# A change to a kernel

A Trainium2 kernel in Tile. Each change is traced through the code before it is run; then its result is given, and at the end why.

## The inputs

From the reference program:

~~~python
D_MODEL = 1024
BATCH = 1
SEQ = 1024
DEPTH = 1
DEC_BATCH = 8
DEC_SEQ = 1
PAST_LEN = 8192
PAGE_SIZE = 128
N_M_HEADS = 4
M_HEAD_DIM = D_MODEL // N_M_HEADS
M_WIDTH = N_M_HEADS * M_HEAD_DIM
CHUNK = 64
POOL_WINDOWS = (2, 4, 8, 16)
N_POOL_GROUPS = len(POOL_WINDOWS)
POOL_GROUP_DIM = D_MODEL // N_POOL_GROUPS
POOL_WIDTH = N_POOL_GROUPS * POOL_GROUP_DIM
POOL_BUF = max(POOL_WINDOWS) - 1
N_MEM = 256
N_X_HEADS = 4
X_HEAD_DIM = D_MODEL // N_X_HEADS
X_WIDTH = N_X_HEADS * X_HEAD_DIM
D_FF = ((8 * D_MODEL // 3 + 127) // 128) * 128
CONV_WIDTH = 3
N_BRANCH = 3
ALPHA = (2.0 * DEPTH) ** 0.25
BETA = (8.0 * DEPTH) ** -0.25
LN_EPS = 1e-5
NEG = -1e30
IN_SPLITS = (M_WIDTH, M_WIDTH, M_WIDTH, M_WIDTH, N_M_HEADS, N_M_HEADS, POOL_WIDTH, X_WIDTH, N_BRANCH * D_MODEL)
IN_WIDTH = sum(IN_SPLITS)
IN_OFFSETS = tuple(int(v) for v in np.cumsum(IN_SPLITS)[:-1])
F_GATE_OFF = 4 * M_WIDTH + N_M_HEADS
kernel_name = "hybrid_mlstm_pool_memxattn_step"
~~~

The reference program's inputs, by name, type and shape:

~~~text
x_prompt: float32 [1, 1024, 1024]
mem_prompt: float32 [1, 256, 1024]
x_sample: float32 [8, 1, 1024]
cache_mem_k: float32 [1, 8, 256, 4, 256]
cache_mem_v: float32 [1, 8, 256, 4, 256]
state_C: float32 [1, 8, 4, 256, 256]
state_n: float32 [1, 8, 4, 256]
state_m: float32 [1, 8, 4]
state_pool: float32 [1, 8, 15, 1024]
state_conv: float32 [1, 8, 2, 5632]
ln_in_g: float32 [1024]
ln_in_b: float32 [1024]
w_in: float32 [1, 1024, 9224]
b_in: float32 [1, 9224]
mh_g: float32 [1, 1024]
w_m_out: float32 [1, 1024, 1024]
w_pool: float32 [1, 4, 256, 256]
pool_scale: float32 [1, 1024]
w_mem_kv: float32 [1, 1024, 2048]
w_x_out: float32 [1, 1024, 1024]
w_o: float32 [1, 1024, 1024]
ln1_g: float32 [1, 1024]
ln1_b: float32 [1, 1024]
w_up: float32 [1, 1024, 5632]
conv_w: float32 [1, 3, 5632]
conv_b: float32 [1, 5632]
w_down: float32 [1, 2816, 1024]
ln2_g: float32 [1, 1024]
ln2_b: float32 [1, 1024]
~~~

## The kernel

This version passes the check below. Parts that the changes do not touch are left out, as marked.

~~~python
from contextlib import ExitStack
import concourse.bass as bass
import concourse.tile as tile
from concourse import mybir
from concourse.masks import make_identity
from concourse._compat import with_exitstack
F32 = mybir.dt.float32
F32R = mybir.dt.float32r
AF = mybir.ActivationFunctionType
OP = mybir.AluOpType
AX = mybir.AxisListType
D = 1024
# ... lines 13 to 70 left out
        while any(self.step(i) is not None for i in range(len(self.lanes))):
            pass
class Split:
    def __init__(self, src, nk, w):
        self.src, self.nk, self.w, self.raw, self.hi, self.pool, self.tile = src, nk, w, None, None, False, None
        self.early = False
class Unit:
    def __init__(self, split, col, nk, mov, evac, chunks=CHUNKS, m=128, ratio=1.0, before=None,
                 ahead=None, after=None, need=None):
        self.split, self.col, self.nk, self.mov, self.evac = split, col, nk, mov, evac
        self.chunks, self.m, self.ratio = chunks, m, ratio
        self.before, self.ahead, self.after, self.need = before, ahead, after, need
        self.wide = False
@with_exitstack
def tile_hybrid_step(ctx: ExitStack, tc: tile.TileContext, x_prompt, mem_prompt, x_sample, cache_mem_k,
# ... lines 86 to 98 left out
    pp = ctx.enter_context(tc.tile_pool(name="psum", bufs=1, space=bass.MemoryType.PSUM))
# ... lines 100 to 110 left out
    def raw_f(t):
        return t.bitcast(F32)
# ... lines 113 to 120 left out
    nc.scalar.activation(warm, ident[:, 0:1], AF.Copy)
# ... lines 122 to 134 left out
    def load(s):
        t = H("raw")[:, :1024] if s.early else wp.tile([128, 1024], F32, tag="w", name=nm("raw"))
        s.raw = t[:, :s.nk * s.w].rearrange("p (k c) -> p k c", k=s.nk)
        nc.sync.dma_start(s.raw, s.src)
    def split_part(s, k):
# ... lines 140 to 144 left out
        nc.scalar.activation(s.hi[:, ks], s.raw[:, ks], AF.Copy)
        (nc.gpsimd if s.pool else nc.vector).tensor_sub(s.lo[:, ks], s.raw[:, ks], raw_f(s.hi[:, ks]))
    def run_units(first_loads):
# ... lines 148 to 154 left out
        split = part = free = 0
        clock = last = space = 0.0
        def load_more(first=0):
            while len(here) < len(order):
                n = len(here)
                s = order[n]
                if n < first or n < min(split + 2, free + NW + 1) or s.early and n < split + EARLY:
                    load(s)
# ... lines 163 to 165 left out
        def tick(us, force=False):
            nonlocal split, part, clock, last
# ... lines 168 to 173 left out
            split_part(order[split], part)
            part += 1
            if part == PARTS:
                split, part = split + 1, 0
# ... lines 178 to 251 left out
    def load_rows():
        for dst, src, n in ((0, b_in[0, :4096], 32), (32, b_in[0, OFF_U:], 40), (72, mh_g[0], 8),
                            (80, pool_scale[0], 8), (88, ln_in_g, 8), (96, ln_in_b, 8), (104, ln1_g[0], 8),
                            (112, ln1_b[0], 8)):
            nc.sync.dma_start(rowsA[dst:dst + n], as_rows(src))
    def load_rest():
        for s in "BC":
            rows[s] = hp.tile([128, 128], F32, tag="h", name=f"rows{s}")
        for dst, t, src in ((0, rows["B"], conv_w[0, 0]), (44, rows["B"], conv_w[0, 1]), (0, rows["C"], conv_w[0, 2]),
                            (44, rows["C"], conv_b[0])):
            nc.sync.dma_start(t[dst:dst + 44], as_rows(src))
# ... lines 263 to 299 left out
    def normalise(out, src, mv, rs, n):
        nc.vector.tensor_scalar(out, src, mv[:n, 0:1], rs[:n], op0=OP.subtract, op1=OP.mult)
# ... lines 302 to 305 left out
    def to_features(rows, c0, n, g0, b0, wait, per=1, spill=None):
        for f in range(8):
# ... lines 308 to 315 left out
            if b0 == LIB:
                nc.scalar.activation(xhi[:, f, c0:c0 + n], tmp[:, :n], AF.Copy)
            else:
                nc.vector.tensor_copy(xhi[:, f, c0:c0 + n], tmp[:, :n])
            nc.vector.tensor_sub(xlo[:, f, c0:c0 + n], tmp[:, :n], raw_f(xhi[:, f, c0:c0 + n]))
# ... lines 321 to 355 left out
    def GX(s, bufs=4):
# ... lines 357 to 361 left out
    def mem_transposes():
        for k in range(8):
# ... lines 364 to 367 left out
            nc.scalar.activation(a, p[:, :256], AF.Copy)
            nc.vector.tensor_sub(b, p[:, :256], raw_f(a))
# ... lines 370 to 374 left out
    def kv_unit(j, split, col):
        f = j % 8
        def evac(ci, c0, n, p):
# ... lines 378 to 380 left out
            nc.scalar.activation(t, p[:, :256], AF.Copy)
        return Unit(split, col, 8, mov_mem, evac, chunks=((0, 256),))
# ... lines 383 to 402 left out
    for j, (s, c) in enumerate(weight_pairs(w_mem_kv[0], 0, 2048)):
# ... lines 404 to 406 left out
        if j == 0:
            def first():
# ... lines 409 to 412 left out
            u.before = first
        if j == 1:
            def second():
# ... lines 416 to 418 left out
            u.before = second
# ... lines 420 to 439 left out
    def gate_prepare():
        w = H("gatew", F32R)[:, :800].rearrange("p (k c) -> p k c", k=8)
        GateSplit.hi = w
        nc.vector.memset(raw_f(w), 0.0)
        for i, o in ((0, 0), (4, 32)):
            nc.vector.tensor_copy(w[:, :, o:o + 4], wg[:, :, i:i + 4])
            nc.vector.tensor_sub(w[:, :, 64 + o:68 + o], wg[:, :, i:i + 4], raw_f(w[:, :, o:o + 4]))
# ... lines 447 to 531 left out
    def head_unit(h, what, kt, split, col):
        f = {"q": 0, "k": 8, "v": 16, "o": 24}[what] + 2 * h + kt
        qi = "qkvo".index(what)
        def evac(ci, c0, n, p):
# ... lines 536 to 540 left out
            elif what == "k":
                nc.scalar.activation(t[:, c0:c0 + n], p[:, :n], AF.Identity, bias=kbias[:, f - 8:f - 7],
                                     scale=1.0 / 16.0)
            elif what == "v":
# ... lines 545 to 556 left out
    def halves(hi, lo, src, scale=None):
        if scale is None:
            nc.scalar.activation(hi, src, AF.Copy)
            nc.vector.tensor_sub(lo, src, raw_f(hi))
        else:
            nc.scalar.activation(hi, src, AF.Copy, scale=scale)
            nc.vector.scalar_tensor_tensor(lo, src, scale, raw_f(hi), op0=OP.mult, op1=OP.subtract)
    def product(out, w, x, first=True, last=True):
        (wh, wl), (xh, xl) = w, x
        nc.tensor.matmul(out, lhsT=wh, rhs=xh, start=first, stop=False)
        nc.tensor.matmul(out, lhsT=wh, rhs=xl, start=False, stop=False)
        nc.tensor.matmul(out, lhsT=wl, rhs=xh, start=False, stop=last)
    def g_mlstm(h):
        Q, K, V, O = ([heads[h, w, k] for k in range(2)] for w in "qkvo")
# ... lines 571 to 579 left out
        def A(c):
# ... lines 581 to 584 left out
            for k in range(2):
                nc.tensor.transpose(p1[:, 256 + k * 128:256 + (k + 1) * 128], V[k][:, sl], ident)
# ... lines 587 to 594 left out
            nc.gpsimd.memset(raw_f(v1[0][:, 256:258]), 1.0)
            nc.gpsimd.memset(raw_f(v1[1][:, 256:258]), 0.0)
# ... lines 597 to 606 left out
            if c:
                for k in range(2):
                    t = K1(dt=F32R)
                    nc.vector.tensor_copy(t[:, :128], Q[k][:, sl])
                    nc.vector.tensor_sub(t[:, 128:], Q[k][:, sl], raw_f(t[:, :128]))
# ... lines 612 to 614 left out
        def B(c):
# ... lines 616 to 632 left out
            if c:
                nc.scalar.activation(hc[:, :257], pn[:, :257], AF.Copy)
# ... lines 635 to 649 left out
        def Cc(c):
# ... lines 651 to 658 left out
            for i in range(2):
                nc.sync.dma_start(hnD[i][h, :, :, c * 128:(c + 1) * 128].rearrange("k p t -> p k t"), raw_f(t[i]))
# ... lines 661 to 680 left out
    def g_sample_mlstm():
        yield 4.0
        sr = H("srows")[0:32, :1024].rearrange("p (q d) -> p q d", q=4)
        for q2 in range(2):
# ... lines 685 to 689 left out
            nc.scalar.activation(sr[:, 2 * q2:2 * q2 + 2], p[0:32, :].rearrange("p (q d) -> p q d", q=2), AF.Copy)
# ... lines 691 to 744 left out
        for j in range(16):
# ... lines 746 to 757 left out
            for i in range(2):
                x = 8 * h + r + 4 * i
                for k in range(2):
                    t = K1()
                    nc.scalar.activation(t, vb[j // 2][:, 2 * i + r % 2], AF.Copy, scale=kwT[:, k, x:x + 1])
# ... lines 763 to 766 left out
            if r == 3:
                for i in range(2):
                    t = K1(4)
                    nc.scalar.activation(t, pq[64 * i + 32:64 * i + 36, :256], AF.Copy)
# ... lines 771 to 787 left out
        for h in range(4):
            for k in range(2):
                g = colA[:, MH + 2 * h + k:MH + 2 * h + k + 1]
                src = p[:, k * 32 + h * 8:k * 32 + (h + 1) * 8]
                a = sh[:, 0, k, h * 8:(h + 1) * 8]
                b = sh[:, 1, k, h * 8:(h + 1) * 8]
                halves(a, b, src, g)
        for i in range(2):
            for k in range(2):
                nc.sync.dma_start(hnD[i][:, k, :, T:].rearrange("h p b -> p h b"),
                                  raw_f(sh[:, i, k]).rearrange("p (h b) -> p h b", h=4))
# ... lines 799 to 812 left out
    def g_xattn(h):
# ... lines 814 to 820 left out
        def split_q(i):
            for k in range(2):
# ... lines 823 to 825 left out
                nc.vector.tensor_sub(t[:, 128:], q, raw_f(t[:, :128]))
# ... lines 827 to 880 left out
    def g_sample_xattn(h):
# ... lines 882 to 892 left out
        tiles = []
        def load(src, j):
            t = H("ck")[:, :1024].rearrange("p (b m d) -> p b m d", b=2, m=2)
            for i in range(2):
                nc.sync.dma_start(t[:, i], src[0, j + 4 * i, :, h].rearrange("(m p) d -> p m d", p=128))
            tiles.append(t)
        load(cache_mem_k, 0)
        load(cache_mem_k, 1)
        yield 10.0
        sc = sp.tile([128, 2, 8], F32, tag="sc", name=nm("sc"))
        for j in range(4):
            load(cache_mem_k, j + 2) if j < 2 else load(cache_mem_v, j - 2)
# ... lines 905 to 931 left out
        for j in range(4):
            if j < 2:
                load(cache_mem_v, j + 2)
# ... lines 935 to 942 left out
        for i in range(2):
            t = K1(4)
            nc.scalar.activation(t, po[64 * i + 32:64 * i + 36, :256], AF.Copy)
# ... lines 946 to 952 left out
        for k in range(2):
            a, b = OT[h][k]
            nc.vector.tensor_copy(a[:, T:], p[:, k * 8:k * 8 + 8])
            nc.vector.tensor_sub(b[:, T:], p[:, k * 8:k * 8 + 8], raw_f(a[:, T:]))
# ... lines 957 to 982 left out
    def xo1_unit(f, split, col):
        def evac(ci, c0, n, p):
            t = chunk_tile()
            nc.scalar.activation(t[:, :n], p[:, :n], AF.Copy)
# ... lines 987 to 1000 left out
        return Unit(split, col, 4, mov_o(2), evac, ahead=ahead, before=lambda: open_gate(2, f))
# ... lines 1002 to 1038 left out
    def load_hn(k):
        HN[k] = [H(f"hn{k}{p}", F32R) for p in "hl"]
        for i in range(2):
            nc.sync.dma_start(raw_f(HN[k][i]), hnD[i][k // 2, k % 2])
# ... lines 1043 to 1057 left out
        return Unit(split, col, 8, mov_hn, evac, ahead=ahead, before=lambda: open_gate(0, f))
# ... lines 1059 to 1092 left out
    def u_unit(f, split, col):
# ... lines 1094 to 1104 left out
        def pooled(u):
# ... lines 1106 to 1129 left out
            nc.scalar.activation(DT[f][0], d, AF.Copy)
            nc.vector.tensor_sub(DT[f][1], d, raw_f(DT[f][0]))
# ... lines 1132 to 1137 left out
    def po_unit(f, split, col):
# ... lines 1139 to 1152 left out
        def mixed(y, g, cs, last):
            (nc.vector if f == 7 else nc.gpsimd).tensor_add(y, y, g)
            yield
            nc.scalar.activation(MH_[f][:, cs], y, AF.Copy)
            nc.vector.tensor_sub(ML_[f][:, cs], y, raw_f(MH_[f][:, cs]))
# ... lines 1158 to 1200 left out
        return Unit(split, col, 8, mov_mix, evac, chunks=(chunk,), ahead=ahead)
# ... lines 1202 to 1227 left out
    def few_to_features(rows):
# ... lines 1229 to 1238 left out
        nc.vector.tensor_sub(xlo[:, :, T:], tmp, raw_f(xhi[:, :, T:]))
# ... lines 1240 to 1243 left out
        tiles = [t for t in tiles if t < 8]
        yield from to_features([(XN[t], 128) for t in tiles], tiles[0] * 128, len(tiles) * 128, L1G, L1B, 1.5,
                               spill=x1D)
        ready.append(f"ln1{tiles[-1]}")
    wo = {}
    for i, (chunk, tiles) in enumerate(PASSES):
# ... lines 1250 to 1256 left out
        on(units[-1], "after", lambda t=tiles, i=i, c0=chunk[0]: (side.add(0, f"rows1{i}", g_rows1(c0, t)),
                                                             side.add(1, f"ln1{i}", g_ln1(t))))
# ... lines 1259 to 1290 left out
    def g_conv(j, isb, rw):
# ... lines 1292 to 1298 left out
        nc.scalar.activation(tl[:, 2 * isb + j % 2, :], rw[:, T - 2:], AF.Copy)
# ... lines 1300 to 1316 left out
    def kept_rows(j):
# ... lines 1318 to 1322 left out
        nc.scalar.activation(o, q[0:10, :], AF.Copy)
# ... lines 1324 to 1327 left out
    def up_unit(j, isb, split, col):
        box = {}
        def evac(ci, c0, n, p):
# ... lines 1331 to 1333 left out
            nc.scalar.activation(box["r"][:, c0:c0 + n], p[:, :n], AF.Copy)
# ... lines 1335 to 1348 left out
    wq, made = [], {"load": 0, "key": 0, "obj": 0, "step": 0, "live": 0, "hold": 0}
    slots = []
    TX = {}
    class Weights:
        def __init__(self, src, steps=(0,)):
            self.src, self.w, self.f, self.steps = src, {}, {}, steps
            self.sums, self.small = 0, False
    def wf_tile(n=512):
        return place["wf"].tile([128, HT], F32, tag="wf", name=nm("wf"))[:, :n]
    def load_weights():
        while made["load"] < len(wq) and made["live"] + made["hold"] < NWF - 2:
            o = wq[made["load"]]
            key = tuple(o.src)[made["key"]]
            o.f[key] = wf_tile(o.src[key].shape[1] * 128)
            nc.sync.dma_start(o.f[key].rearrange("p (k c) -> p k c", c=128), o.src[key])
            made["live"] += 1
            made["key"] += 1
            if made["key"] == len(o.src):
                made["key"] = 0
                made["load"] += 1
    def sum_weights(o, n):
        f, add = o.f, nc.vector.tensor_add
        while o.sums < n:
            if made["obj"] == made["load"]:
                return False
            if o.sums == 0:
                f[5] = wf_tile()
                add(f[5], f[21], f[4])
            elif o.sums == 1:
                f[6] = wf_tile()
                add(f[6], f[5], f[1])
            else:
                add(f[21], f[1], f[21])
                f[7] = f.pop(21)
            o.sums += 1
        return True
    def prepare():
        if made["obj"] == len(wq) or not (slots or wq[made["obj"]].small):
            return False
        o = wq[made["obj"]]
        key = o.steps[made["step"]]
        if len(o.src) > 1:
            if not sum_weights(o, {1: 1, 2: 2}.get(key, 3)):
                return False
            if key == 3:
                nc.vector.tensor_add(o.f[2], o.f[2], o.f[6])
                o.f[3] = o.f[2]
        elif key not in o.f:
            return False
        src = o.f[key]
        n = src.shape[1]
        if o.small:
            slot = None
            t = place["wf"].tile([128, HT], F32R, tag="wf", name=nm("whs"))
            hi, lo = t[:, :n], t[:, n:2 * n]
            made["hold"] += 1
        else:
            slot = slots.pop(0)
            t = wp.tile([128, 1024], F32R, tag="w", name=nm("whl")) if slot == "w" else H("whl", F32R)
            hi, lo = t[:, :n], t[:, 512:512 + n]
        nc.scalar.activation(hi, src, AF.Copy)
        nc.vector.tensor_sub(lo, src, raw_f(hi))
        o.w[key] = [x.rearrange("p (k c) -> p k c", c=128) for x in (hi, lo)] + [slot]
        for k in {6: (1,), 7: (7,), 5: (5,), 3: (2, 3, 6), 4: (4,), 0: (0,)}.get(key, ()):
            o.f.pop(k)
        made["live"] -= key in (6, 7, 3, 4, 0)
        made["step"] += 1
        if made["step"] == len(o.steps):
            made["step"] = 0
            made["obj"] += 1
        load_weights()
        return True
    def ready_weights(o, key):
        while key not in o.w:
            if not prepare():
                assert False, (key, slots, made)
    def release(o, key):
        if o.small:
            made["hold"] -= 1
        else:
            slots.append(o.w[key][2])
    def x_part(m, k, s):
        if m in (6, 7, 4):
            a, b = part(m, 0, k), part(m, 1, k)
            return a[:, s * HB:(s + 1) * HB], b[:, s * HB:(s + 1) * HB]
        kk, c0 = {1: (0, 0), 2: (4, 0), 3: (4, HT), 5: (0, HT)}[m]
        c0 += s * HB
        return xhi[:, kk + k, c0:c0 + HB], xlo[:, kk + k, c0:c0 + HB]
    def open_ffn():
        wait_for("ln11")
        ph.close()
        for name in ("wf", "st"):
            place[name] = ph.enter_context(tc.tile_pool(name=f"ffn_{name}", reuse_waits="tile",
                                                        bufs=NWF if name == "wf" else 2))
        slots[:] = ["x", "x"]
        made["live"] = 6
        side.add(0, "parts", g_parts())
        side.add(1, "first", g_first())
    N1 = []
    def part(m, p, k):
        return TX[m][p][k // 2][:, k % 2 * HT:(k % 2 + 1) * HT]
    def g_parts():
        TX.update({m: [[H("tx", F32R)] for _ in range(2)] for m in (6, 7, 4)})
        V = nc.vector
        quarters = {}
        def load_half(k, a):
            h = H("xq") if k % 2 else None
            for b in range(2):
                x = h[:, b * HT:(b + 1) * HT] if k % 2 else wf_tile(HT)
                nc.sync.dma_start(x, x1D[k + 4 * a][:, b * HT:(b + 1) * HT])
                quarters.setdefault(k, []).append(x)
# ... lines 1460 to 1469 stand in the diff
        load_weights()
        yield 3.0
        for k in range(4):
            x11, x12, x21, x22 = quarters.pop(k)
            if k == 2:
                for m in (6, 7, 4):
                    for p in range(2):
                        TX[m][p].append(H("tx", F32R))
            n1 = wf_tile(HT) if k % 2 else x12
# ... lines 1479 to 1499 stand in the diff
        k = last_part.k
        h, l = xhi[:, k, HT:], xlo[:, k, HT:]
        nc.scalar.activation(h, N1[k], AF.Copy)
        nc.vector.tensor_sub(l, N1[k], raw_f(h))
        made["live"] -= 1
        last_part.k += 1
    last_part.k = 0
    def g_first():
        yield 12.0
        n = 0
        while not made.get("open"):
            o = wq[0]
            if prepare():
                yield 1.5
            elif made["load"] and o.sums < 3 and sum_weights(o, o.sums + 1):
                yield 1.5
            else:
                load_weights()
                yield 1.0
    on(units[n0 + 5], "before", open_ffn)
    on(units[-2], "before", lambda: slots.extend("ww"))
    on(units[-1], "before", lambda: slots.extend("www"))
    class Pair:
        def __init__(self, j):
            self.j = j
            a, b = j * 128, FF + j * 128
            q = lambda k, c: w_up[0, k * 512:(k + 1) * 512, c:c + 128].rearrange("(k p) c -> p k c", p=128)
            a11, a12, a21, a22 = q(0, a), q(1, a), q(0, b), q(1, b)
            self.w = Weights({1: a11, 21: a21, 4: a22, 2: a12}, SEQ)
            self.out = None
            wq.append(self.w)
    def small(s):
        return place["st"].tile([128, HB], F32, tag=s, bufs=2 if s == "u2" else 1, name=nm(s))
    class Half:
        def __init__(self, u, s):
            self.u, self.s = u, s
            self.c1, self.c2 = slice(s * HB, (s + 1) * HB), slice(HT + s * HB, HT + (s + 1) * HB)
            self.bank = {}
        def rows(self, i):
            if self.u.out is None:
                self.u.out = [R("hup"), R("hup")]
            return self.u.out[i]
        def product(self, m):
            u = self.u
            ready_weights(u.w, m)
            onto = {6: 1, 5: 1, 3: 1, 4: 7}.get(m)
            if onto is None:
                self.bank[m] = pp.tile([128, 512], F32, tag="d", bufs=3, name=nm("pd")) if m == 1 else PS("pd")
            p = self.bank[onto or m][:, :HB]
            wh, wl = u.w.w[m][:2]
            for k in range(4):
                xh, xl = x_part(m, k, self.s)
                for n, (a, b) in enumerate(((wh, xh), (wh, xl), (wl, xh))):
                    nc.tensor.matmul(p, lhsT=a[:, k], rhs=b, start=onto is None and k + n == 0,
                                     stop=k == 3 and n == 2, skip_group_check=onto is not None)
            if self.s:
                release(u.w, m)
            if m in (1, 6, 5):
                t = small({1: "t1", 6: "u2", 5: "v"}[m])
                nc.scalar.activation(t, p, AF.Copy)
                setattr(self, f"s{m}", t)
            elif m == 2:
                nc.vector.tensor_add(self.rows(0)[:, self.c1], p, self.s1)
            elif m == 3:
                nc.scalar.activation(self.rows(0)[:, self.c2], p, AF.Copy)
            elif m == 4:
                nc.vector.scalar_tensor_tensor(self.rows(1)[:, self.c1], p, -1.0, self.s6, op0=OP.mult, op1=OP.subtract)
        def c22(self):
            nc.vector.scalar_tensor_tensor(self.rows(1)[:, self.c2], self.bank[7][:, :HB], -1.0, self.s5, op0=OP.mult,
                                           op1=OP.subtract)
    def conv_pair(j, out):
        if j % 2 == 0:
            TL[j // 2] = sp.tile([128, 4, 10], F32, tag="tl", bufs=2, name=nm("tl"))
        tl = TL[j // 2]
        c = {}
        def begin(i):
            ft = j + NFF * i
            c[i] = R("cv")
            nc.scalar.activation(c[i], out[i], AF.Identity, bias=colB[:, 132 + ft:133 + ft],
                                 scale=colB[:, 88 + ft:89 + ft])
            nc.scalar.activation(tl[:, 2 * i + j % 2, :], out[i][:, T - 2:], AF.Copy)
# ... lines 1581 to 1605 left out
        before = None
# ... lines 1607 to 1645 left out
    def stage_split(gi, k, c0, c1):
        kk = (gi % 2) * 4 + k
        nc.scalar.activation(xhi[:, kk, c0:c1], stage[gi][k][:, c0:c1], AF.Copy)
        nc.vector.tensor_sub(xlo[:, kk, c0:c1], stage[gi][k][:, c0:c1], raw_f(xhi[:, kk, c0:c1]))
    piece = {}
    todo = [(k, b) for b in range(2) for k in range(4)]
    def early_stage(i, m):
# ... lines 1653 to 1658 left out
        def place_piece(k, b):
            c = slice(b * HT, (b + 1) * HT)
            nc.scalar.activation(xhi[:, k, c], piece[k, b], AF.Copy)
            nc.vector.tensor_sub(xlo[:, k, c], piece.pop((k, b)), raw_f(xhi[:, k, c]))
# ... lines 1663 to 1668 left out
        elif i == 2:
# ... lines 1670 to 1816 left out
    for i, (chunk, tiles) in enumerate(PASSES):
# ... lines 1818 to 1872 left out
~~~

## The check

Each version is built for the chip and then run in the instruction-level simulator with its race detector on. The run must end, and the outputs must be finite and agree with the reference within bounds. A version can fail by a data race, a semaphore race, a deadlock, NaN or inf, wrong values, a read of memory that it has not written, or a refusal by the build. The simulator fills memory that was never written with NaN and refuses most reads of bytes that still belong to an earlier tile. Tile gives a tile its slot at its first write; tiles of one tag take their slots in the order in which the code first writes them, while other ready work may be reordered; a deadlock over slots is found when the kernel is built.

## Change 1, to the kernel above

~~~diff
--- before.py
+++ after.py
@@ -1460,10 +1460,14 @@
         def load(k):
             load_half(k, 0)
             load_half(k, 1)
-        def split(m, k, src):
-            h, l = part(m, 0, k), part(m, 1, k)
-            nc.scalar.activation(h, src, AF.Copy)
-            V.tensor_sub(l, src, raw_f(h))
+        first, second = [], []
+        def split(*sums):
+            for m, k, src in second:
+                V.tensor_sub(part(m, 1, k), src, raw_f(part(m, 0, k)))
+            for m, k, src in first:
+                nc.scalar.activation(part(m, 0, k), src, AF.Copy)
+            second[:] = first
+            first[:] = sums
         load(0)
         load(1)
         yield 6.0
@@ -1479,21 +1483,23 @@
             V.tensor_sub(x22, x22, x12)
             V.tensor_sub(n1, x11, x12)
             N1.append(n1)
-            yield 1.0
-            split(7, k, x22)
+            split((7, k, x22))
+            yield 1.5
             V.scalar_tensor_tensor(x11, x22, -1.0, x11, op0=OP.mult, op1=OP.subtract)
-            yield 1.2
-            split(6, k, x11)
+            split((6, k, x11))
+            yield 1.5
             if k == 0:
                 load_half(2, 0)
             V.scalar_tensor_tensor(x21, x11, -1.0, x21, op0=OP.mult, op1=OP.subtract)
-            yield 1.2
-            split(4, k, x21)
+            split((4, k, x21))
             if k == 0:
                 load_half(2, 1)
             elif k == 1:
                 load(3)
-            yield 1.2
+            yield 1.5
+        split()
+        yield 0.8
+        split()
         made["live"] -= 2
         load_weights()
     def last_part():
~~~

### Trace

1. The diff in order.
 - Hunk 1 replaces `split(m, k, src)`, which emitted the hi copy (ScalarE) and lo subtraction (VectorE) at once. The new `split(*sums)` works through lists `first` and `second`: lo for `second`, hi for `first`, then a shift. It touches the `TX` tiles (`H("tx", F32R)`) and the sources `x22`, `x11`, `x21`.
 - Hunk 2 passes tuples, moves and resizes the yields, moves `load_half(2, 1)` and `load(3)` ahead of the third yield, and adds two empty `split()` calls before `made["live"] -= 2`.
 - No PSUM bank, shape, tag name or explicit semaphore changes.

2. The shift by hand. Number the calls c1=(7,0), c2=(6,0), c3=(4,0), c4=(7,1), c5=(6,1), c6=(4,1), c7 to c9 for k=2, c10 to c12 for k=3, c13 and c14 empty. Call n emits lo of c(n-2), then hi of c(n-1).
 - c1 emits nothing. c2 emits hi7(0). c3 emits lo7(0), hi6(0). c4 emits lo6(0), hi4(0).
 - c8 emits lo4(1), hi7(2).
 - c13 emits lo6(3), hi4(3); c14 emits lo4(3), and its `first` is empty.
 `second[:] = first` copies the items before `first[:] = sums` replaces them, so there is no aliasing. All 12 sums get both halves.

3. Is each hi written before its lo reads it? lo of a call comes one call after its hi, so the read follows the write in the code, and Tile supplies the ScalarE-to-VectorE semaphore. Engines, dtypes and slices are those of the old `split`: a Copy into float32r and a subtraction into float32r. Legality is unchanged.

4. Does a source change while its split is pending?
 - `x22` is finished by `V.tensor_sub(x22, x22, x12)` before c1, then only read by the `x11` operation.
 - `x11` is rewritten by `V.scalar_tensor_tensor(x11, x22, ...)` before c2, after `n1` has read it, then only read.
 - `x21` is rewritten before c3 and never again.
 - `n1` at even k is `x12`, which is never a split source.
 The next k pops fresh tiles, and the tuple holds the tile itself rather than a loop name. The delayed reads see the intended values.

5. Does the late `part(m, p, k)` pick the right tile? At k=2 the second six tiles are appended before c7. c7 emits lo6(1) and hi4(1), for which k//2 is 0, the older tile. c8 emits hi7(2), for which k//2 is 1, by then appended. At k=0 the first six exist from `TX.update`. The indices are right.

6. The `wf` slots now live longer. `made["live"] = 6` reserves six, and `load_weights` stops at `NWF - 2`. Can a delayed read close a cycle?
 - At `load_half(2, 0)`, after c2: x11, x12, x21, x22 of k=0 plus two new tiles make six.
 - At `load_half(2, 1)`, after c3: x22 was last read by lo7(0) in c3. x11 is held until c4, x21 until c5. With x12 and the four k=2 tiles that is seven.
 - `n1` for k=1 would make eight and stands in the code before c4.
 Suppose only six are available: the last k=2 tile waits on x11, and n1(1) waits on x21 as well.

7. Question: does the release of x11(0) or x21(0) depend on n1(1)? x11(0) needs lo6(0), which needs hi6(0) from c3. x21(0) needs hi4(0) in c4 and lo4(0) in c5. These read x11(0), x21(0) and `TX` halves only. The x11(1) update between c4 and c5 does depend on n1(1), through a read before its overwrite, but lo4(0) does not use x11(1). Ready work may be scheduled ahead of a first write that lacks its slot, so both releases happen and the wait is not circular. The `wf` first-write order does not bind them, since they write `TX`.

8. Later `wf` trips. k=2 makes no new tile. At n1(3): N1(0), N1(1), N1(2), x11(2), x21(2) and n1 make six; x22(2) was released by lo7(2) in c9. `made["live"] -= 2` follows c14, when no part source is still needed except the four `N1`. The account leaves 4, matching the four subtractions in `last_part`. The extra tiles of `sum_weights` fall under the `- 2`.

9. The slots of `H`. First writes of `TX` at k=0 now run hi7, lo7, hi6, lo6, hi4, lo4 over c2 to c5, in the same order as before. `load(3)` comes after c6, when all six are first written. If its two `xq` tiles need k=1's slots, those are freed by lo6(1) in c7 and lo4(1) in c8. Both read only older tiles, and lo4(1) precedes hi7(2), the first write of the second `TX` set. No cycle there either. The bodies of `H` and its slot count are left out, as is the interleaving with `H("whl")` from `g_first`; final demand (12 `TX`, two `xq`, the `whl` tiles) is unchanged.

10. Could the sync queue jam? DMAs waiting on slots for k=2 or k=3 stand behind already emitted loads of k=0 and k=1, and the releases come from ScalarE and VectorE operations on data already loaded. None of those needs a DMA queued later.

11. Are consumers emitted after the last halves? `x_part` reads `TX` for m in 6, 7, 4. Declared time per k goes from 4.6 to 4.5, plus one 0.8 at the end: 18.4 becomes 18.8. Steps go from 16 to 13. The lines that finish the side lanes before the first `product`, and that call `last_part`, are left out. The shift is 0.4, and the generator still emits everything before it ends; the printed lines show no consumer tied to an intermediate yield.

12. Weighing. No race follows, since every access is on Tile tiles and tracked; values are unchanged because sources stay still. The riskiest new access is the late lo4(0) read of x21(0), holding a `wf` slot past n1(1). It closes on `V.tensor_sub(part(m, 1, k), src, raw_f(part(m, 0, k)))`, which needs nothing written after n1(1). The residual risk is a slot cycle through the unseen `H` count or side-lane order. The forecast is a pass.

Verdict before the run: it passes the check (chance of passing: 80 in 100).

### Result

The version deadlocked.

~~~text
DeadlockException: Deadlock detected!
Tile wf_2737_16432 (needed by I-16433, InstTensorTensor from kernel.py::1379) is waiting for a slot of tag 'wf' of pool 'ffn_wf' (bufs=12); all of that tag's slots are held by wf_2711_16277, wf_2712_16279, wf_2713_16281, wf_2723_16341, wf_2724_16343, wf_2725_16345, wf_2726_16347, wf_2731_16404, wf_2732_16406, wf_2733_16411, wf_2734_16413, wf_2735_16415.
Tile pd_2756_16584 (needed by I-16585, InstMatmult from kernel.py::208) is waiting for a slot of tag 'd' of pool 'psum' (bufs=3); all of that tag's slots are held by pd_2742_16457, pd_2747_16503, pd_2754_16546.
If the tiles on a line above must be live at the same time, raise bufs= for their tag or give some of them another tag.
  line 1875, in kernel: with _tile.TileContext(nc) as tc:
~~~

## Trying a fix

The first line names f[6] of `sum_weights` (1379) as the waiter; twelve slots are held. By creation order the holders are likely x11(0), x12(0), x21(0), four weights, four k=2 loads and f[5]. `made["live"] = 6` plus four loads gives ten; f[5] and f[6] fill twelve. Since lo6(0) moved to c4 and lo4(0) to c5, `load_half(2, 1)` after c3 makes seven part tiles. `g_first` asks for f[6] before c4. Step 7 missed that the add into f[6] stands in the code before lo6(0) and lo4(0), all three on VectorE, and waits for a slot that they would free: likely the cycle. The 'd' line is likely downstream. One repair is to keep parts at six in code order, n1(1) included. Loading after c5 does so without shrinking the weights' reserve.

~~~diff
--- before.py
+++ after.py
@@ -1491,9 +1491,9 @@
             if k == 0:
                 load_half(2, 0)
+            elif k == 1:
+                load_half(2, 1)
             V.scalar_tensor_tensor(x21, x11, -1.0, x21, op0=OP.mult, op1=OP.subtract)
             split((4, k, x21))
-            if k == 0:
-                load_half(2, 1)
-            elif k == 1:
+            if k == 1:
                 load(3)
             yield 1.5
~~~

Parts now hold six at `load_half(2, 0)`, six with n1(1) after lo7(0), and six again at `load_half(2, 1)`, because lo6(0) and lo4(0) stand in c4 and c5. At n1(3) they hold six too. With four weights, f[5] and f[6] that is twelve, so code order always frees a slot. The order within `quarters` stays. The remaining risk is H: `load(3)` briefly overlaps the k=1 `xq` tiles, at ten tiles against fourteen later, and its slot count is left out. Chance of passing: 86 in 100.

The patched version passed the check.

The pass confirms the count: moving only `load_half(2, 1)` behind c5 keeps the parts within six slots, and the build ends; the patched version was not run on a chip. It cures the fault for the check and gives up two calls of lead for that load; both delayed halves stay. The runs do not show the exact wait cycle.

## Why change 1 failed

The `wf` tag was overbooked. The rule comes from the code's own bookkeeping: parts in `made["live"] = 6`, weights up to `NWF - 2`, and the last two slots for `f[5]` and `f[6]`. While the parts keep to that reserve, the code order itself always frees a slot in time. Before the change each `split` emitted both halves at once, so every k=0 source was finished before `load_half(2, 1)`, and the parts peaked at six.

On a chip. The build stops while the instructions are being ordered, so no program exists and nothing reaches a chip.

The trace in hindsight. Step 6 had the decisive count. It wrote "that is seven" and "would make eight" against a reserve of six, then asked only whether the part tiles could wait for one another.

Steps 6 and 7 left out the other users of the tag: the loaded weight tiles and the sums that `g_first` interleaves, `f[5] = wf_tile()` and `f[6] = wf_tile()`. Step 8 then said the tiles of `sum_weights` "fall under the `- 2`", which holds only while the parts keep to six. The printed lines show before any run that the tag can be overbooked: seven part tiles, `NWF - 8` weight tiles and two sums make `NWF + 1`. Whether all of them meet depends on the side-lane order, which is left out; the message shows twelve slots held and `f[6]` waiting.

Step 7's claim that both releases happen, so that "the wait is not circular", rested on reordering, which did not free the slots here. Step 12's claim that lo4(0) "needs nothing written after n1(1)" is false as well: lo4(0) reads hi4(0), which c4 writes after n1(1) in the code. The patched version kept those late reads and moved one load behind them. The counts in steps 2 and 11 hold.

To carry over. When a change defers the last read of pooled tiles, recount the live tiles at every allocation of that tag, other users included, against the reserve that the code's own bookkeeping assumes. Do not rely on ready work being reordered to free a slot.
